# A change to a kernel

A Trainium2 kernel in raw Bass. Each change is traced through the code before it is run; then its result is given, and at the end why.

## The inputs

From the reference program:

~~~python
D_MODEL = 1024
BATCH = 1
SEQ = 256
DEPTH = 1
DEC_BATCH = 8
DEC_SEQ = 8
PAST_LEN = 2048
PAGE_SIZE = 128
D_CONF = D_MODEL
CONF_KERNEL = 31
D_SSM = D_MODEL
SSM_HEAD_DIM = 64
SSM_HEADS = D_SSM // SSM_HEAD_DIM
SSM_GROUPS = 2
SSM_HPG = SSM_HEADS // SSM_GROUPS
SSM_STATE = 128
SSM_CONV = 4
SSD_CHUNK = 128
XBC_DIM = D_SSM + 2 * SSM_GROUPS * SSM_STATE
D_MIX = D_CONF + D_SSM
IN_COLS = 2 * D_CONF + D_SSM + XBC_DIM + SSM_HEADS
MOE_GROUPS = 4
EXPERTS_PER_GROUP = 8
N_EXPERTS = MOE_GROUPS * EXPERTS_PER_GROUP
TOP_K_INNER = 2
D_EXPERT = D_MODEL // 2
EPS = 1e-6
kernel_name = 'hymba_conformer_ssd_hmoe_step'
~~~

The reference program's inputs, by name, type and shape:

~~~text
x_prompt: float32 [1, 256, 1024]
x_sample: float32 [8, 8, 1024]
state_conf_conv: float32 [1, 8, 30, 1024]
state_ssm_conv: float32 [1, 8, 3, 1536]
state_ssm: float32 [1, 8, 16, 64, 128]
ln_mix: float32 [1, 1024]
w_in: float32 [1, 1024, 4624]
conf_dw_w: float32 [1, 31, 1024]
conf_dw_b: float32 [1, 1024]
conf_ln_g: float32 [1, 1024]
conf_ln_b: float32 [1, 1024]
ssm_conv_w: float32 [1, 4, 1536]
ssm_conv_b: float32 [1, 1536]
ssm_dt_bias: float32 [1, 16]
ssm_a_log: float32 [1, 16]
ssm_d: float32 [1, 16]
ssm_norm_g: float32 [1, 1024]
w_out: float32 [1, 2048, 1024]
ln_ffn: float32 [1, 1024]
router_group_w: float32 [1, 1024, 4]
router_group_b: float32 [1, 4]
router_expert_w: float32 [1, 4, 1024, 8]
router_expert_b: float32 [1, 4, 8]
expert_w_gate: float32 [1, 32, 1024, 512]
expert_w_up: float32 [1, 32, 1024, 512]
expert_w_down: float32 [1, 32, 512, 1024]
ln_final: float32 [1024]
~~~

## The kernel

This version passes the check below. Parts that the changes do not touch are left out, as marked.

~~~python
from contextlib import ExitStack
import concourse.bass as bass
from concourse import mybir
ALU = mybir.AluOpType
ACT = mybir.ActivationFunctionType
AX = mybir.AxisListType
F32 = mybir.dt.float32
I32 = mybir.dt.int32
P = 128
D = 1024
KD = D // P
TP = 256
NB, TB = 8, 8
TS = NB * TB
T = TP + TS
TILES = [(0, 128), (128, 128), (256, 64)]
# ... lines 17 to 23 left out
XC_N = XBC // P
C_UA, C_UB, C_Z, C_X, C_DT = 0, D, 2 * D, 3 * D, 3 * D + XBC
# ... lines 26 to 30 left out
NE, EG, NG = 32, 8, 4
FE = 512
CAP = 64
MAXPASS = T // CAP
NC_POOL = 6
BIG = 8192.0
R = 6
UNIT = 4096
UNITS = ["ub0", "ua0", "ub1", "ua1", "x0", "x1", "x2", "z0", "z1", "o0", "o1", "o2", "o3"]
# ... lines 40 to 45 left out
EXPERT = expert_units()
# ... lines 47 to 50 left out
def bank_jobs():
    jobs = [(("xt", r, q), "dve") for r in range(3) for q in range(2)]
    for half in range(2):
        for c0 in (4 * half, 4 * half + 2):
# ... lines 55 to 84 left out
    jobs += [(("yos",), "dve"), (("yoT",), "dve")]
    for c in range(2):
        jobs += [(("sts", c, q), "dve") for q in range(2)]
    jobs += [((name,), "act") for name in ("rms4", "rms14", "rms", "rms1")]
    for c in range(2, NC):
        jobs += [(("sts", c, q), "dve") for q in range(2)]
    jobs += [(("out", 0, q), "dve") for q in range(2)] + [(("out", 1, 0), "dve")]
# ... lines 92 to 98 stand in the diff
N_CONV = J[("ac", 0)]
# ... lines 100 to 108 stand in the diff
    until.update({name: len(JOBS) for name in OUT_JOBS})
    until[("mean",)] = J[("seg", 0, 2)]
    banks, prev, last, held, own = [], [], {}, {}, {}
    b = -1
    for n, (name, _) in enumerate(JOBS):
        for wide in aside.get(n, []):
            k = 3 + OUT_JOBS.index(wide) if wide in OUT_JOBS else fixed.get(wide, (b + 1) % 8)
# ... lines 116 to 131 left out
def moe_jobs():
    tokens = lambda i: [("tokens", (i, h), "xgt", 2 * i + h + 1) for h in range(2)]
    down = lambda i: [("down", 2 * i + j, "yo", 2 * i + j + 1) for j in range(2)]
    jobs = tokens(0)
# ... lines 136 to 140 left out
MOE_JOBS = moe_jobs()
M = {(kind, at): n for n, (kind, at, _, _) in enumerate(MOE_JOBS)}
# ... lines 143 to 146 left out
def build(nc, A, O):
    hn_dram = nc.dram_tensor("hn_scratch", (T, D), F32).ap()
    with ExitStack() as ctx:
        def sb(name, shape, dt=F32):
            return ctx.enter_context(nc.sbuf_tensor(name, shape, dt))
        sems = {}
        def S(name):
            if name not in sems:
                sems[name] = ctx.enter_context(nc.semaphore("s_" + name))
            return sems[name]
        bank = [ctx.enter_context(nc.psum_tensor(f"bank{i}", [P, 512], F32)) for i in range(8)]
        ring = sb("ring", [P, R, UNIT])
        xv = sb("x_v_y", [P, 3 * D + 2 * NC * T])
# ... lines 160 to 170 left out
        zf, vf, xcf, yf = flat(zz), vy[:, 0:NC * T], xcx[:, 0:XC_N * T], vy[:, NC * T:]
        ident = sb("ident", [P, P])
        masks = sb("masks", [P, 5 * P])
        tri, later, before, ones = (masks[:, P * i:P * i + P] for i in range(4))
# ... lines 175 to 180 left out
        lnffn = sb("lnffn", [P, KD])
# ... lines 182 to 235 left out
        hn = vy[:, 0:3 * D].rearrange("p (r d) -> p r d", r=3)
        xgt = zf[:, 0:D].rearrange("p (k s) -> p k s", k=KD)
# ... lines 238 to 250 left out
        at = [UNIT]
        def moe(n):
            at[0] += n
            assert at[0] <= NC * U_W + KD * T
            return ra[:, at[0] - n:at[0]]
# ... lines 256 to 262 stand in the diff
        t32 = r3(moe(3 * NE))
# ... lines 264 to 270 stand in the diff
        slotno = moe(CAP)
        desc4, desc8, tokid, halfrow = moe(NG), moe(EG), moe(3), moe(1)
        cnt, wsl = moe(NE), moe(NE + 1)
        gidx = moe(NE + 2).bitcast(I32)
        gpair = moe(NE // 2).bitcast(I32)
        gtok = moe(NE + 1)
        pair_tok, pair_w = moe(NE // 2), moe(NE // 2)
        gcur = [moe(1).bitcast(I32) for _ in range(2)]
        mcount = moe(1).bitcast(I32)
        wait_word = moe(6)
        tokno = moe(T)
        back = [masks[:, T * b:T * b + T] for b in range(2)]
        gat = moe(D)
# ... lines 284 to 295 stand in the diff
            return slice(TILES[r][0], TILES[r][0] + TILES[r][1])
        def bc(ap, shape):
            return ap.to_broadcast(shape)
        def wait(eng, sem, value):
            if isinstance(value, int) and value <= 0:
                return
            eng.wait_ge(sem, value)
        def wait_apart(eng, sem, value):
            eng.wait_ge(S("ident"), 1)
            eng.wait_ge(sem, value)
        filled = S("filled")
        free = {"act": S("act_read"), "dve": S("dve_read")}
        def take(pe, *name):
            n = J[name]
            if PREV[n] is not None:
                pe.wait_ge(free[JOBS[PREV[n]][1]], RANK[PREV[n]] + 1)
            return bank[BANK[n]]
        def got(eng, *name):
            eng.wait_ge(filled, J[name] + 1)
            return bank[BANK[J[name]]]
# ... lines 316 to 318 left out
        def after_read(eng, *name):
            eng.wait_ge(*read_of(name))
        ring_in = [S(f"ring_in{s}") for s in range(R)]
        def landed(eng, unit):
            n = UNITS.index(unit)
            eng.wait_ge(ring_in[n % R], 16 * (n // R + 1))
            return ring[:, n % R, :]
        mix_slot = [ring[:, (N_MIX + m) % R, :] for m in range(R)]
        e_slot = [xcx[:, 0:UNIT], mix_slot[2], mix_slot[0], mix_slot[3], rb[:, 0:UNIT], mix_slot[1], mix_slot[4],
                  mix_slot[5], ra[:, 0:UNIT], vy[:, D:D + UNIT], xv[:, 0:UNIT]]
        n_slot = len(e_slot)
        expert_in = [S(f"expert_in{s}") for s in range(n_slot)]
        def expert_landed(eng, m, e):
            j = E_AT[m, e]
            if j == n_slot - 2:
                eng.wait_ge(S("tenth_half"), 16)
            if j in (n_slot, n_slot + 1):
                eng.wait_ge(S("first_halves"), 32)
            eng.wait_ge(expert_in[j % n_slot], 16 * (j // n_slot + 1))
            return e_slot[j % n_slot]
        ctx.enter_context(nc.allow_non_contiguous_dma(reason="small parameters and state rows"))
        block = ctx.enter_context(nc.Block())
        w_in = A["w_in"][0].rearrange("(p k) c -> p k c", k=KD)
        w_out = A["w_out"][0].rearrange("(c p) n -> p c n", p=P)
        def expert_src(m, e):
            w = [A["expert_w_gate"], A["expert_w_up"], A["expert_w_down"]][m % 3]
            v = w[0, e] if isinstance(e, int) else w[0, bass.ds(e, 1)].rearrange("e a b -> (e a) b")
            return v.rearrange("(p k) f -> p (k f)", p=P)
        @block.sync
        def _(sp_):
            def load_x(r, sem):
                t0, n = TILES[r]
                src = A["x_prompt"][0, t0:t0 + n, :] if r < 2 else A["x_sample"].rearrange("b t d -> (b t) d")
                sp_.dma_start(xt[0:n, r, :], src).then_inc(sem, 16)
# ... lines 353 to 357 left out
            col = {"ub": C_UB, "ua": C_UA, "x": C_X, "z": C_Z}
            def slot_free(n):
                if n >= R:
                    old = UNITS[n - R]
                    if old == "o3":
                        sp_.wait_ge(filled, J[("outs",)] + 1)
                    elif old[0] == "o":
                        sp_.wait_ge(S("wo_used"), int(old[1]) + 1)
                    else:
                        sp_.wait_ge(filled, J[last[old]] + 1)
            def load_unit(n):
                kind, i = UNITS[n][:-1], int(UNITS[n][-1])
                if kind == "o":
                    dst, src = ring[:, n % R, :].rearrange("p (c n) -> p c n", c=4), w_out[:, 4 * i:4 * i + 4, :]
                else:
                    c0 = col[kind] + 512 * i
                    dst, src = ring[:, n % R, :].rearrange("p (k c) -> p k c", k=KD), w_in[:, :, c0:c0 + 512]
                sp_.dma_start(dst, src).then_inc(ring_in[n % R], 16)
            n_o0 = UNITS.index("o0")
            for n in range(n_o0 + 1):
                slot_free(n)
                load_unit(n)
                if n == 1:
                    ld = lambda dst, src: sp_.dma_start(dst, src).then_inc(S("par_in"), 16)
# ... lines 382 to 390 left out
            def load_expert(j):
                sp_.dma_start(e_slot[j % n_slot], expert_src(*EXPERT[j])).then_inc(expert_in[j % n_slot], 16)
# ... lines 393 to 398 left out
            sp_.wait_ge(filled, J[("seg", 1, 3)] + 1)
# ... lines 400 to 407 left out
            sp_.wait_ge(filled, J[("yos",)] + 1)
# ... lines 409 to 414 left out
            for c in range(NC):
# ... lines 416 to 423 left out
                if c == 4:
                    slot_free(N_MIX + 3)
                    load_expert(3)
            sp_.wait_ge(filled, J[("sts", NC - 1, 1)] + 1)
            load_x(2, S("x_again"))
            load_expert(4)
            sp_.wait_ge(S("h0_out1"), 64)
            load_expert(5)
# ... lines 432 to 448 stand in the diff
            sp_.wait_ge(S("gu_done"), 1)
            for j in (n_slot, n_slot + 1):
                load_half(j, 1, expert_in[j % n_slot])
            for j in range(n_slot + 2, len(EXPERT)):
                m, e = EXPERT[j - n_slot]
# ... lines 454 to 467 left out
            with sp_.If(over > CAP):
                sp_.wait_ge(S("dn_done"), NE)
                with sp_.Fori(0, MAXPASS - 1) as q:
                    with sp_.Fori(0, NE) as e:
                        sp_.wait_ge(S("sl_next"), q * NE + e + 1)
                        for m in range(3):
                            sp_.dma_start(ring[:, m, :], expert_src(m, e)).then_inc(S("sl_w"), 16)
# ... lines 475 to 485 left out
        def _(pool):
            own = [0]
            def link(ins):
                own[0] += 1
                ins.then_inc(S("pool_own"), 1)
                pool.wait_ge(S("pool_own"), own[0])
# ... lines 492 to 500 left out
            sel = lambda o, pat, op, fill, base, cm: pool.affine_select(
                out=o, in_=o, compare_op=op, fill=fill, base=base, pattern=pat, channel_multiplier=cm)
            sel(ident[:, :], [[-1, P]], ALU.not_equal, 1.0, 0, 1).then_inc(S("ident"), 1)
# ... lines 504 to 528 left out
            def tap(k):
# ... lines 530 to 536 left out
                pool.wait_ge(filled, J[("us", 1)] + 1)
                out = vv[:, :, TP:T].rearrange("p c (b t) -> p c b t", b=NB)
                pool.tensor_tensor(out, acc, tmp4, ALU.add).then_inc(S("conv_s"), 1)
# ... lines 540 to 549 left out
            pool.wait_ge(filled, J[("in", "x", 3)] + 1)
            link(pool.memset(cm, 0.0))
            pool.wait_ge(S("dta"), 1)
            pool.tensor_tensor(smask2, bc(laterb[:, :].unsqueeze(1), [P, H // G, TS]),
                               bc(dta2.unsqueeze(2), [P, H // G, TS]), ALU.mult).then_inc(S("smask2"), 1)
            pool.wait_ge(filled, J[("in", "x", 7)] + 1)
            for r in range(2):
                pool.tensor_tensor(smask[r], bc(later[:, :].unsqueeze(1), [P, H, P]),
                                   bc(dta[:, r, :].unsqueeze(2), [P, H, P]), ALU.mult).then_inc(S("smask"), 1)
# ... lines 559 to 574 left out
            for r in range(2):
                pool.wait_ge(S("dte"), r + 1)
                after_read(pool, "xT", r, 1)
                pool.tensor_tensor(xw[r].rearrange("p (h c) -> p h c", h=H),
                                   xdt[r].rearrange("p (h c) -> p h c", h=H),
                                   bc(dte[:, r, :].unsqueeze(2), [P, H, HD]), ALU.mult).then_inc(S("xw"), 1)
# ... lines 581 to 592 left out
            pool.dma_start(rbias[:, 0:NG], A["router_group_b"].to_broadcast([P, NG])).then_inc(S("wr_in"), 16)
# ... lines 594 to 596 left out
            pool.iota(slotno.rearrange("p (h j i) -> p h j i", h=2, i=2),
                      [[CAP // 2, 2], [1, CAP // 4], [CAP // 4, 2]], base=0,
                      channel_multiplier=0, allow_small_or_imprecise_dtypes=True)
            pool.iota(desc4, [[-1, NG]], base=NG, channel_multiplier=0, allow_small_or_imprecise_dtypes=True)
            pool.iota(desc8, [[-1, EG]], base=EG, channel_multiplier=0, allow_small_or_imprecise_dtypes=True)
            pool.iota(tokid, [[P, 3]], base=-int(BIG), channel_multiplier=1, allow_small_or_imprecise_dtypes=True)
            pool.iota(tokno, [[1, T]], base=0, channel_multiplier=0, allow_small_or_imprecise_dtypes=True)
# ... lines 604 to 623 stand in the diff
                pool.memset(gat[0:CAP, :], 0.0).then_inc(S("sl_next"), 1)
                with pool.Fori(0, MAXPASS - 1) as q:
                    pool.wait_ge(S("sl_idx"), q + 1)
# ... lines 627 to 639 left out
        def _(pe):
# ... lines 641 to 709 left out
            def total(name, quarters):
                after_read(pe, name + "4")
                pe.matmul(take(pe, name)[:, 0:T], ones[:, :], quarters, start=True, stop=True).then_inc(filled, 1)
# ... lines 713 to 865 left out
            for i in range(NB // 2):
                for b in STATE_ORDER[2 * i + 2:2 * i + 4]:
                    states_T(b)
                for g in range(G):
                    for j in range(2):
                        b = STATE_ORDER[2 * i + j]
                        after_read(pe, "h0T", b, g)
                        rows, c0 = TS * g + 32 * j, TS * b + 32 * j
# ... lines 874 to 954 left out
            logits(take(pe, "lg2"), 2).then_inc(filled, 1)
            def residual(r, halves=range(2)):
                n = TILES[r][1]
                pe.wait_ge(S("x2"), r + 1)
                for q in halves:
                    dst = acc[2 * r + q][:, :] if r < 2 else acc[4][TS * q:TS * q + TS, :]
# ... lines 961 to 967 stand in the diff
                k = TILES[r][1]
                return pe.matmul(pt[:, NE * to:NE * (to + n)].rearrange("p (a e) -> p a e", e=NE), m[0:k, :],
                                 bc(aa[0:k, r:r + 1, :], [k, n, NE]), **st)
            counts(ones, 0, 1, 3, start=True, stop=False)
            counts(before, 0, 0, start=False, stop=False)
            counts(before, 1, 1, start=False, stop=False)
# ... lines 974 to 988 stand in the diff
                        ins = pe.matmul(pt[CAP * h:CAP * h + CAP, 0:2 * NE], osel[0:n, w, r, :],
# ... lines 990 to 999 stand in the diff
                    ins = pe.transpose(to[:, P * k:P * k + P], gat[:, 4 * h + k:D:KD], ident[:, :])
                ins.then_inc(S("xg_T"), 1)
            def tokens_T_more():
                for k in range(KD):
                    ins = pe.transpose(b_t[:, CAP * k:CAP * k + CAP], gat[0:CAP, k:D:KD], ident[0:CAP, 0:CAP])
                return ins
            def carry_wait():
                pe.transpose(b_t[:, 0:P], ident[:, :], ident[:, :])
            def gate_up(to, x, wg, wu, first=False):
                for k in range(KD):
# ... lines 1010 to 1015 stand in the diff
                        ins.then_inc(S("gu_half"), 1)
                return ins
            def hidden_T(i):
# ... lines 1019 to 1033 left out
            def down_half(to, x, wd, q):
                for k in range(4):
                    for h in range(2):
                        c0 = D * k + 512 * q + 256 * h
# ... lines 1038 to 1054 left out
            def combine(i, part):
                if part == 0:
                    pe.wait_ge(S("places"), i + 1)
                    pe.wait_ge(S("yo"), 2 * i + 2)
# ... lines 1059 to 1068 stand in the diff
                        combine(i - 1, 0)
                    gate, up = expert_landed(pe, 0, e), expert_landed(pe, 1, e)
                    to = job_free(pe, "gate", e)
                    pe.wait_ge(S("xgt"), 2 * i + 2 if e else 1)
                    gate_up(to, xgt[:, :, own_half[e % 2]], gate, up, first=e == 0).then_inc(S("gu_done"), 1)
                more = i + 1 < NE // 2
# ... lines 1075 to 1081 stand in the diff
                    tokens_T(i + 1, 1)
                if i:
                    combine(i - 1, 2)
                if more:
# ... lines 1086 to 1090 left out
            down_half(job_free(pe, "down", NE - 1), hidt[:, :, own_half[1]], w_down, 0).then_inc(S("dn_half"), 1)
            pe.wait_ge(S("hidt"), NE // 2)
            down_half(job_bank("hidden", NE // 2 - 1), hidt[:, :, own_half[1]], w_down, 1).then_inc(S("dn_done"), 1)
            with pe.If(over > CAP):
# ... lines 1095 to 1101 stand in the diff
                        pe.wait_ge(S("sl_g"), 16 * (n + 1))
                        carry_wait()
                        tokens_T_more().then_inc(S("sl_xT"), 1)
                        pe.wait_ge(S("sl_x"), n + 1)
                        pe.wait_ge(S("sl_w"), 48 * (n + 1))
                        gate_up(b_gu, xgt_more, ring[:, 0, :], ring[:, 1, :]).then_inc(S("sl_gu"), 1)
# ... lines 1108 to 1112 left out
                        to_tokens(back[0][0:CAP, :], yo_more).then_inc(S("sl_back"), 1)
# ... lines 1114 to 1124 left out
        def _(act):
# ... lines 1126 to 1136 left out
            ld = lambda dst, src: act.dma_start(dst, src).then_inc(S("ssm_in"), 16)
# ... lines 1138 to 1143 left out
            def glu_parts(c0):
                for c in (c0, c0 + 1):
                    pt = got(act, "in", "b", c)
                    wait(act, S("glu"), c - 3)
                    act.activation(sig[c % 4], pt[:, 0:T], ACT.Sigmoid).then_inc(free["act"], 1)
                for c in (c0, c0 + 1):
                    pt = got(act, "in", "a", c)
                    wait(act, S("glu"), c - 1)
                    act.activation(uac[c % 2], pt[:, 0:T], ACT.Copy).then_inc(free["act"], 1)
            act.wait_ge(filled, J[("xt", 2, 1)] + 1)
# ... lines 1154 to 1157 left out
            act.activation(par[:, :, :], v[:, :, N_SPAR:], ACT.Copy).then_inc(S("par"), 1)
# ... lines 1159 to 1179 left out
            act.activation(dtr[:, T:T + TS], pt[0:H, TP:T], ACT.Copy).then_inc(free["act"], 1)
# ... lines 1181 to 1191 left out
            for c in range(XC_N):
                pt = got(act, "in", "x", c)
                act.activation(xb[:, c, SH:SH + TP], pt[:, 0:TP], ACT.Copy)
                act.activation(xs[:, c, :], pt[:, TP - SH:T], ACT.Copy).then_inc(free["act"], 1)
# ... lines 1196 to 1211 left out
            def scan_a(r):
                act.activation(dte[:, r, :], got(act, "ac", r)[:, 0:H], ACT.Exp).then_inc(free["act"], 1)
                after_read(act, "ac", r)
                act.sem_inc(S("dte"), 1)
# ... lines 1216 to 1218 left out
            def quarters(name, dst):
                act.activation(dst, got(act, name)[:, 0:T], ACT.Copy, scale=1.0 / 32).then_inc(free["act"], 1)
# ... lines 1221 to 1264 left out
            for q in range(2):
                act.activation(hp[:, 4 * q:4 * q + 4, :], c4(got(act, "st", 0, q)), ACT.Copy).then_inc(free["act"], 1)
# ... lines 1267 to 1275 left out
            for q in range(2):
                act.activation(hpt[:, 4 * q:4 * q + 4, :], c4(got(act, "hpT", q)), ACT.Copy).then_inc(free["act"], 1)
# ... lines 1278 to 1285 left out
            for c, b in enumerate(STATE_ORDER):
# ... lines 1287 to 1289 left out
                act.activation(h0t[c % 4][:, 0:512], pt[:, :], ACT.Copy).then_inc(free["act"], 1)
# ... lines 1291 to 1308 left out
            def normed(r):
                n = TILES[r][1]
                act.wait_ge(S("rinv"), r + 1)
                act.activation(hn[0:n, r, :], xt[0:n, r, :], ACT.Copy, scale=rst[0:n, 3 + r:4 + r])\
                    .then_inc(S("hn"), 1)
            for r, (t0, n) in enumerate(TILES):
                square2(r)
                normed(r)
                act.wait_ge(S("hn"), r + 1)
                act.dma_start(hn_dram[t0:t0 + n, :], hn[0:n, r, :]).then_inc(S("hn_out"), 16)
            act.wait_ge(S("g_in"), 1)
# ... lines 1320 to 1325 stand in the diff
                wait(act, S("hid"), e - 1)
                act.activation(sil[b], job_bank("gate", e)[0:CAP, :], ACT.Silu).then_inc(S("sil"), 1)
            def rows_back(e):
                act.wait_ge(S("dn_done"), e + 1)
                pt = job_bank("down", e)
# ... lines 1331 to 1334 left out
            for i in range(NE // 2):
# ... lines 1336 to 1338 left out
                wait(act, S("dn_done"), 2 * i)
# ... lines 1340 to 1345 left out
            with act.If(over > CAP):
                with act.Fori(0, MAXPASS - 1) as q:
                    with act.Fori(0, NE) as e:
                        n = q * NE + e
                        act.wait_ge(S("sl_gu"), n + 1)
                        act.activation(sil[0], b_gu[0:CAP, :], ACT.Silu).then_inc(S("sl_sil"), 1)
# ... lines 1352 to 1359 left out
            def part(to, of, rows):
# ... lines 1361 to 1382 left out
        def _(dve):
            own = [0]
            def link(ins):
                own[0] += 1
                ins.then_inc(S("dve_own"), 1)
                dve.wait_ge(S("dve_own"), own[0])
            tt_ = lambda out, a, b, op: dve.tensor_tensor(out, a, b, op)
            stt = lambda out, a, s_, b, op0, op1: dve.scalar_tensor_tensor(out=out, in0=a, scalar=s_, in1=b,
# ... lines 1391 to 1397 left out
            def x_gain(r):
                n = TILES[r][1]
                for q in range(2):
                    pt = got(dve, "xt", r, q)
                    v = pt[:, :].rearrange("p (k t) -> p k t", k=4)[:, :, 0:n]
                    tt_(ht[:, 4 * q:4 * q + 4, toks(r)], v,
                        bc(lnmix[:, 4 * q:4 * q + 4].unsqueeze(2), [P, 4, n]), ALU.mult).then_inc(free["dve"], 1)
# ... lines 1405 to 1411 left out
            def conv(src, dst, w, bias_row, taps, chunks, ready, sem, step, between=None):
                n = 0
                for c0 in range(0, chunks, 2):
# ... lines 1415 to 1417 left out
                    for k in range(taps):
                        for c in (c0, c0 + 1):
                            v, acc = src[:, c, k:k + TP], bank[6 + c % 2][:, 0:TP]
                            o = acc if k < taps - 1 else dst[:, c, 0:TP]
                            if k == 0:
                                wait(dve, sem, c - 1)
                                ins = dve.tensor_scalar(o, v, w[:, c, 0:1], w[:, c, bias_row:bias_row + 1],
                                                        ALU.mult, ALU.add)
                            else:
                                dve.wait_ge(step, n if k == taps - 1 and c > c0 else n - 1)
# ... lines 1428 to 1431 left out
                            else:
                                ins.then_inc(sem, 1)
            d48 = dtk[:, :, :].rearrange("p r h -> p (r h)")
            def softplus(c0):
                if c0 == 4:
# ... lines 1437 to 1440 left out
                    stt(sp[:, 0, :], d48, -1.0, d48, ALU.mult, ALU.max).then_inc(S("dt_abs"), 1)
# ... lines 1442 to 1471 left out
            dve.sem_inc(S("v_mean"), 1)
            c4 = lambda t: t[:, :].rearrange("p (c i) -> p c i", c=4)
            def scan_in(r):
                for q in range(2):
                    pt = got(dve, "xT", r, q)
                    tt_(xdt[r][:, 512 * q:512 * q + 512].rearrange("p (h c) -> p h c", h=8),
                        pt[:, :].rearrange("p (h c) -> p h c", h=8),
                        bc(dtk[:, r, 8 * q:8 * q + 8].unsqueeze(2), [P, 8, HD]), ALU.mult).then_inc(free["dve"], 1)
                pt = got(dve, "bc", r)
                dve.tensor_copy(bt[r], pt[:, 0:G * NS])
                tt_(cbm[r], pt[:, 256:512].rearrange("p (g i) -> p g i", g=G),
                    bc(tri[:, :].unsqueeze(1), [P, G, P]), ALU.mult).then_inc(free["dve"], 1)
# ... lines 1484 to 1498 left out
            tt_(vv[:, :, :], vv[:, :, :], bc(lnr.unsqueeze(1), [P, NC, T]), ALU.mult).then_inc(S("v_norm"), 1)
            h8 = lambda t: t.rearrange("p (h c) -> p h c", h=8)
            pt = got(dve, "xT2")
            tt_(h8(xdt2), h8(pt[:, :]), bc(dtk2.unsqueeze(2), [P, 8, HD]), ALU.mult).then_inc(free["dve"], 1)
# ... lines 1503 to 1507 left out
            tt_(seg2, seg2, bc(cbm2.unsqueeze(1), [P, 8, TS]), ALU.mult).then_inc(S("mdone"), 1)
            after_read(dve, "ac2")
            tt_(h8(xw2), h8(xdt2), bc(dte2.unsqueeze(2), [P, 8, HD]), ALU.mult).then_inc(S("xw2"), 1)
# ... lines 1511 to 1520 left out
            dve.sem_inc(S("hp_done"), 1)
# ... lines 1522 to 1525 left out
            for q in range(2):
                v = yt[:, 4 * q:4 * q + 4, toks(1)]
                tt_(v, v, c4(got(dve, "yd", 1, q)), ALU.add).then_inc(free["dve"], 1)
# ... lines 1529 to 1538 left out
            tt_(h8(yob), h8(pt[:, :]), bc(eat.unsqueeze(2), [P, 8, HD]), ALU.mult).then_inc(free["dve"], 1)
# ... lines 1540 to 1542 left out
            tt_(v, v, pt[:, :].rearrange("p (k g t) -> p g k t", k=4, g=G), ALU.add).then_inc(free["dve"], 1)
            after_read(dve, "yoT")
            def state_update(c):
# ... lines 1546 to 1553 left out
                dve.sem_inc(S("h0_new"), 1)
# ... lines 1555 to 1572 left out
            def out_add(r, halves):
                for q in halves:
                    pt = got(dve, "out", r, q)
                    v = xt[:, r, 512 * q:512 * q + 512]
                    tt_(v, v, pt[:, :], ALU.add).then_inc(free["dve"], 1)
                if q == 1:
                    after_read(dve, "out", r, 1)
                    dve.sem_inc(S("x2"), 1)
            def out_add_few():
# ... lines 1582 to 1587 left out
                dve.sem_inc(S("x2"), 1)
            def h2_gain(r):
                n = TILES[r][1]
                for q in range(2):
                    pt = got(dve, "h2", r, q)
                    v = pt[:, :].rearrange("p (k t) -> p k t", k=4)[:, :, 0:n]
                    tt_(h2t[:, 4 * q:4 * q + 4, toks(r)], v,
                        bc(lnffn[:, 4 * q:4 * q + 4].unsqueeze(2), [P, 4, n]), ALU.mult).then_inc(free["dve"], 1)
# ... lines 1596 to 1620 left out
            biased("lg2", [2])
            def col(n):
                return cols[:, n, :]
            def wide(n, w):
# ... lines 1625 to 1638 stand in the diff
            link(dve.tensor_reduce(le, t32.rearrange("p r (g e) -> p r e g", g=NG), AX.X, ALU.add))
# ... lines 1640 to 1654 stand in the diff
            tt_(first.rearrange("p u (j s) -> p u j s", j=2), bc(slotno.unsqueeze(1).unsqueeze(1), [P, 3, 2, CAP]),
                bc(first_at.unsqueeze(3), [P, 3, 2, CAP]), ALU.is_equal).then_inc(S("first"), 1)
# ... lines 1657 to 1682 stand in the diff
                dve.tensor_scalar(gidx[:, 0:NE], pt[:, 0:NE], BIG, None, ALU.add)
                dve.tensor_scalar(gtok[:, 0:NE], pt[:, 0:NE], BIG, None, ALU.add)
                return dve.tensor_copy(wsl[:, 0:NE], pt[:, NE:2 * NE])
            def pair_values(pt):
                for j in range(2):
                    rows = slice(CAP * j, CAP * j + CAP)
                    dve.tensor_scalar(pair_tok[rows, :], pt[rows, j:NE:2], BIG, None, ALU.add)
                    ins = dve.tensor_copy(pair_w[rows, :], pt[rows, NE + j:2 * NE:2])
                return ins
            def pair_indices(pt):
                for j in range(2):
                    rows = slice(CAP * j, CAP * j + CAP)
                    ins = dve.tensor_scalar(gpair[rows, 1:], pt[rows, 2 + j:NE:2], BIG, None, ALU.add)
                return ins
# ... lines 1697 to 1712 stand in the diff
                wait(dve, S("hid_T"), i)
                for e in (2 * i, 2 * i + 1):
                    dve.wait_ge(S("sil"), e + 1)
                    tt_(hid[e % 2], sil[e % 2], job_bank("gate", e)[CAP:P, :], ALU.mult).then_inc(S("hid"), 1)
# ... lines 1717 to 1720 left out
                wait(dve, S("added"), i - 1)
# ... lines 1722 to 1734 left out
            half_back(job_bank("down", NE - 1), 0).then_inc(S("yo_half"), 1)
            dve.wait_ge(S("dn_done"), NE)
            half_back(job_bank("hidden", NE // 2 - 1), 1).then_inc(S("yo"), 1)
            over = dve.value_load(mcount[0:1, 0:1], min_val=0, max_val=T)
            with dve.If(over > CAP):
                dve.wait_ge(S("added"), NE // 2 - 1)
                with dve.Fori(0, MAXPASS - 1) as q:
# ... lines 1742 to 1748 stand in the diff
                    with dve.Fori(0, NE) as e:
                        n = q * NE + e
                        dve.wait_ge(S("sl_xT"), n + 1)
                        tokens_more().then_inc(S("sl_x"), 1)
                        dve.wait_ge(S("sl_sil"), n + 1)
                        tt_(hid[0], sil[0], b_gu[CAP:P, :], ALU.mult).then_inc(S("sl_hid"), 1)
# ... lines 1755 to 1763 left out
            def scaled(dst, m, r, gain):
                stt(dst, acc[m][:, :], rst[:, 3 + r:4 + r], gain, ALU.mult, ALU.mult).then_inc(S("y_final"), 1)
# ... lines 1766 to 1785 left out
    arrays, ins, outs = {}, {}, {}
# ... lines 1787 to 1789 left out
        ins[name] = nc.dram_tensor(f"in_{name}", a.shape, mybir.dt.from_np(a.dtype), kind="ExternalInput").ap()
# ... lines 1791 to 1795 left out
~~~

## The check

Each version is built for the chip and then run in the instruction-level simulator with its race detector on. The run must end, and the outputs must be finite and agree with the reference within bounds. A version can fail by a data race, a semaphore race, a deadlock, NaN or inf, wrong values, a read of memory that it has not written, or a refusal by the build. The simulator fills memory that was never written with NaN and refuses most reads of bytes that still belong to an earlier tile.

## Change 1, to the kernel above

~~~diff
--- before.py
+++ after.py
@@ -92,7 +92,7 @@
     jobs += [(("h2", 0, q), "dve") for q in range(2)] + [(("out", 1, 1), "dve")]
     jobs += [(("h2", 1, q), "dve") for q in range(2)] + [(("outs",), "dve")]
     jobs += [(("lg",), "dve")] + [(("h2", 2, q), "dve") for q in range(2)]
-    jobs += [(("lg2",), "dve"), (("rank",), "dve"), (("first",), "dve"), (("slots",), "dve")]
+    jobs += [(("lg2",), "dve"), (("rank",), "dve"), (("sel", 0), "act"), (("sel", 1), "act"), (("slots",), "dve")]
     return jobs
 JOBS = bank_jobs()
 J = {name: n for n, (name, _) in enumerate(JOBS)}
@@ -100,9 +100,9 @@
 OUT_JOBS = [("out", r, q) for r in range(2) for q in range(2)] + [("outs",)]
 def bank_table():
     fixed = {("yos",): 2, ("mean",): 3, ("h2", 2, 0): 1, ("h2", 2, 1): 2, ("lg2",): 0, ("rank",): 1,
-             ("first",): 0, ("slots",): 2}
+             ("sel", 0): 0, ("sel", 1): 2, ("slots",): 2}
     aside = {J[("mean",)]: [("mean",)], J[("h0T", 0, 0)]: [("yos",)], J[("yoT",)]: OUT_JOBS, J[("h2", 0, 0)]: [("lg",)]}
-    for name in (("h2", 2, 0), ("h2", 2, 1), ("lg2",), ("rank",), ("first",), ("slots",)):
+    for name in (("h2", 2, 0), ("h2", 2, 1), ("lg2",), ("rank",), ("sel", 0), ("sel", 1), ("slots",)):
         aside[J[name]] = [name]
     until = {name: J[name] + 1 for name in fixed}
     until[("lg",)] = J[("lg",)] + 1
@@ -256,7 +256,7 @@
         r3 = lambda t: t.rearrange("p (r n) -> p r n", r=3)
         lg = r3(moe(3 * 36))
         ee = moe(2 * 3 * NE).rearrange("p (o u e) -> p o u e", o=2, u=3)
-        tee = moe(2 * 3 * NE).rearrange("p (o u e) -> p o u e", o=2, u=3)
+        tee = zf[:, D:D + 2 * 3 * NE].rearrange("p (o u e) -> p o u e", o=2, u=3)
         aa = r3(moe(3 * NE))
         og, sg4, t4 = (r3(moe(3 * NG)) for _ in range(3))
         le, o1, o2, s8, t8 = (r3(moe(3 * EG)) for _ in range(5))
@@ -264,7 +264,8 @@
         at[0] = UNIT + 1024
         cols = moe(3 * 16).rearrange("p (n r) -> p n r", r=3)
         val = moe(2 * 3 * 2 * NE).rearrange("p (o u c e) -> p o u c e", o=2, u=3, c=2)
-        osel = zf[:, 0:2 * 3 * CAP].rearrange("p (o u s) -> p o u s", o=2, u=3)
+        osel, osel_more = (zf[:, c0:c0 + 2 * 3 * CAP].rearrange("p (o u s) -> p o u s", o=2, u=3)
+                           for c0 in (D + 2 * 3 * NE, 0))
         first = zf[:, 2048:2048 + 3 * P].rearrange("p (u s) -> p u s", u=3)
         first_off, first_at = (zf[:, 2048 + 3 * P + 6 * b:2048 + 3 * P + 6 * b + 6].rearrange("p (u j) -> p u j", u=3)
                                for b in range(2))
@@ -284,12 +285,12 @@
         hid_pair = ra[:, UNIT + 512:UNIT + 1024]
         b_gu, b_t, b_dn = bank[0], bank[1], bank[2]
         def job_bank(kind, at):
-            return bank[M[kind, at] % 3]
+            return bank[(M[kind, at] + 1) % 3]
         def job_free(pe, kind, at):
             n = M[kind, at]
             if n >= 3:
                 pe.wait_ge(S(MOE_JOBS[n - 3][2]), MOE_JOBS[n - 3][3])
-            return bank[n % 3]
+            return bank[(n + 1) % 3]
         acc = bank[3:8]
         M_SSUM, M_G1, M_M1, M_M2, M_E, M_R, M_W1, M_W2, M_S1, M_S2, M_T, M_D = range(12)
         def toks(r):
@@ -432,17 +433,17 @@
             for m in range(4, R):
                 slot_free(N_MIX + m)
                 load_expert(m + 2)
-            sp_.wait_ge(filled, J[("lg2",)] + 1)
-            load_expert(n_slot - 3)
             def load_half(j, h, sem):
                 part = slice(UNIT // 2 * h, UNIT // 2 * h + UNIT // 2)
                 sp_.dma_start(e_slot[j % n_slot][:, part], expert_src(*EXPERT[j])[:, part]).then_inc(sem, 16)
-            sp_.wait_ge(S("hn_out"), 48)
-            load_half(n_slot - 2, 0, S("tenth_half"))
-            sp_.wait_ge(S("gath_begun"), 1)
-            load_half(n_slot - 2, 1, expert_in[n_slot - 2])
+            load_half(n_slot - 2, 1, S("tenth_half"))
+            sp_.wait_ge(filled, J[("lg2",)] + 1)
+            load_expert(n_slot - 3)
             sp_.wait_ge(S("kept"), 1)
             load_expert(n_slot - 1)
+            sp_.wait_ge(S("hn_out"), 48)
+            sp_.wait_ge(filled, J[("sel", 1)] + 1)
+            load_half(n_slot - 2, 0, expert_in[n_slot - 2])
             sp_.wait_ge(S("gu_half"), 1)
             for j in (n_slot, n_slot + 1):
                 load_half(j, 0, S("first_halves"))
@@ -604,20 +605,16 @@
             pool.memset(halfrow, 0.0)
             pool.memset(gidx, int(BIG)).then_inc(S("rconst"), 1)
             pool.wait_ge(filled, J[("outs",)] + 1)
-            link(pool.memset(gat, 0.0))
             pool.wait_ge(S("hn_out"), 48)
             pool.wait_ge(S("idx"), 1)
             def carry_wait(w):
                 pool.tensor_tensor(wait_word[:, w:w + 1], halfrow, halfrow, ALU.add)
-            for i in range(NE // 2):
-                wait(pool, S("xg_T"), 2 * i)
+            for i in range(1, NE // 2):
+                pool.wait_ge(S("xg_T"), 2 * i)
                 pool.indirect_dma_start(gat, None, hn_dram[:, :],
                                         bass.IndirectOffsetOnAxis(ap=gpair[:, i:i + 1], axis=0),
                                         bounds_check=T - 1, oob_is_err=False).then_inc(S("gath"), 16)
-                if i == 0:
-                    pool.memset(wait_word[:, 0:1], 0.0).then_inc(S("gath_begun"), 1)
-                    pool.wait_ge(S("idx"), 2)
-            pool.wait_ge(S("gath"), 16 * (NE // 2))
+            pool.wait_ge(S("gath"), 16 * (NE // 2 - 1))
             over = pool.value_load(mcount[0:1, 0:1], min_val=0, max_val=T)
             with pool.If(over > CAP):
                 pool.wait_ge(S("xg_T"), NE)
@@ -961,7 +958,8 @@
                     ins = pe.matmul(dst, ident[0:n, 0:n], xt[0:n, r, 512 * q:512 * q + 512], start=True, stop=False)
                 return ins
             residual(0)
-            residual(1, [0])
+            residual(1)
+            residual(2).then_inc(S("kept"), 1)
             pe.wait_ge(S("chosen"), 1)
             pt = take(pe, "rank")
             def counts(m, r, to, n=1, **st):
@@ -974,15 +972,16 @@
             counts(ones, 1, 2, 2, start=False, stop=False)
             counts(before, 2, 2, start=False, stop=False)
             counts(ones, 2, 3, start=False, stop=True).then_inc(filled, 1)
-            residual(2)
+            pe.wait_ge(S("hn"), 3)
             pe.wait_ge(S("first"), 1)
-            pt = take(pe, "first")
-            for r in range(3):
-                n = TILES[r][1]
-                ins = pe.matmul(pt[:, 0:1], first[0:n, r, :], tokid[0:n, r:r + 1], start=r == 0, stop=r == 2)
-            ins.then_inc(filled, 1)
-            residual(1, [1]).then_inc(S("kept"), 1)
-            def slot_values(pt):
+            for h in range(2):
+                pt = take(pe, "sel", h)
+                for r in range(3):
+                    n = TILES[r][1]
+                    ins = pe.matmul(pt[:, :], first[0:n, r, :], hn[0:n, r, 512 * h:512 * h + 512],
+                                    start=r == 0, stop=r == 2)
+                ins.then_inc(filled, 1)
+            def slot_values(pt, osel):
                 for n_, (r, w) in enumerate([(r, w) for r in range(3) for w in range(2)]):
                     n = TILES[r][1]
                     for h in range(2):
@@ -990,10 +989,6 @@
                                         val[0:n, w, r, :, :].rearrange("p c e -> p (c e)"),
                                         start=n_ == 0, stop=n_ == 5)
                 return ins
-            pe.wait_ge(S("osel"), 1)
-            slot_values(take(pe, "slots")).then_inc(filled, 1)
-            after_read(pe, "first")
-            pe.wait_ge(free["act"], len([1 for _, who in JOBS if who == "act"]))
             def tokens_T(i, h):
                 to = job_free(pe, "tokens", (i, h))
                 for k in range(4):
@@ -1010,6 +1005,8 @@
                     st = dict(start=k == 0, stop=k == KD - 1)
                     if first and k == 4:
                         pe.wait_ge(S("xgt"), 2)
+                        pe.wait_ge(S("osel"), 1)
+                        slot_values(take(pe, "slots"), osel).then_inc(filled, 1)
                     pe.matmul(to[0:CAP, :], x[:, k, :], wg[:, FE * k:FE * k + FE], **st)
                     ins = pe.matmul(to[CAP:P, :], x[:, k, :], wu[:, FE * k:FE * k + FE], **st)
                     if first and k == 3:
@@ -1059,10 +1056,10 @@
                 ins = to_tokens(back[i % 2], yo_of, (PARTS[:3], PARTS[3:5], PARTS[5:])[part])
                 if part == 2:
                     ins.then_inc(S("added"), 1)
-            pe.wait_ge(S("gath"), 16)
+            after_read(pe, "rank")
+            after_read(pe, "sel", 1)
             for h in range(2):
                 tokens_T(0, h)
-            after_read(pe, "slots")
             for i in range(NE // 2):
                 for e in (2 * i, 2 * i + 1):
                     if i and e % 2:
@@ -1075,7 +1072,9 @@
                 if i:
                     combine(i - 1, 1)
                 if more:
-                    pe.wait_ge(S("gath"), 16 * (i + 2))
+                    if i == 0:
+                        after_read(pe, "slots")
+                    pe.wait_ge(S("gath"), 16 * (i + 1))
                     tokens_T(i + 1, 0)
                 hidden_T(i)
                 if more:
@@ -1095,7 +1094,7 @@
                 pe.wait_ge(S("yo"), NE)
                 with pe.Fori(0, MAXPASS - 1) as q:
                     pe.wait_ge(S("sl_osel"), q + 1)
-                    slot_values(b_gu).then_inc(S("sl_slots"), 1)
+                    slot_values(b_gu, osel_more).then_inc(S("sl_slots"), 1)
                     wait_apart(pe, S("sl_idx"), q + 1)
                     with pe.Fori(0, NE) as e:
                         n = q * NE + e
@@ -1320,6 +1319,8 @@
             act.activation(sg4[:, :, :], sg4[:, :, :], ACT.Exp).then_inc(S("g_exp"), 1)
             act.wait_ge(S("e_in"), 1)
             act.activation(cols[:, M_E, :], cols[:, M_D, :], ACT.Exp).then_inc(S("e_exp"), 1)
+            for h in range(2):
+                act.activation(gat[:, 512 * h:512 * h + 512], got(act, "sel", h)[:, :], ACT.Copy).then_inc(free["act"], 1)
             def silu(e):
                 b = e % 2
                 act.wait_ge(S("gu_done"), e + 1)
@@ -1625,14 +1626,12 @@
                 return bc(cols[:, n, :].unsqueeze(2), [P, 3, w])
             def first_max(vals, w, mx, out, desc, tmp_):
                 link(dve.tensor_reduce(col(mx), vals, AX.X, ALU.max))
-                for r in range(3):
-                    ins = stt(tmp_[:, r, :], vals[:, r, :], col(mx)[:, r:r + 1], desc, ALU.is_equal, ALU.mult)
-                link(ins)
+                link(tt_(tmp_, vals, wide(mx, w), ALU.is_equal))
+                link(tt_(tmp_, tmp_, bc(desc.unsqueeze(1), [P, 3, w]), ALU.mult))
                 link(dve.tensor_reduce(col(M_T), tmp_, AX.X, ALU.max))
                 link(tt_(out, tmp_, wide(M_T, w), ALU.is_equal))
             groups = lg[:, :, 0:NG]
             first_max(groups, NG, M_SSUM, og, desc4, t4)
-            tt_(sg4, groups, wide(M_SSUM, NG), ALU.subtract).then_inc(S("g_in"), 1)
             by_group = lambda t: t.rearrange("p r (g e) -> p r g e", g=NG)
             of_group = bc(og.unsqueeze(3), [P, 3, NG, EG])
             link(tt_(by_group(t32), by_group(lg[:, :, NG:]), of_group, ALU.mult))
@@ -1640,15 +1639,17 @@
             first_max(le, EG, M_M1, o1, desc8, s8)
             link(stt(le, o1, -3.0e38, le, ALU.mult, ALU.add))
             first_max(le, EG, M_M2, o2, desc8, s8)
-            tt_(col(M_D), col(M_M2), col(M_M1), ALU.subtract).then_inc(S("e_in"), 1)
             in_group = lambda t: bc(t.unsqueeze(2), [P, 3, NG, EG])
             link(tt_(s8, o1, o2, ALU.add))
             tt_(by_group(aa), in_group(s8), of_group, ALU.mult).then_inc(S("chosen"), 1)
+            tt_(sg4, groups, wide(M_SSUM, NG), ALU.subtract).then_inc(S("g_in"), 1)
+            tt_(col(M_D), col(M_M2), col(M_M1), ALU.subtract).then_inc(S("e_in"), 1)
             for w, oo in enumerate((o1, o2)):
                 ins = tt_(by_group(ee[:, w]), in_group(oo), of_group, ALU.mult)
             link(ins)
+            dve.wait_ge(S("chosen"), 1)
+            dve.tensor_scalar(first_off, aa[:, :, 0:2], -BIG, BIG, ALU.mult, ALU.add).then_inc(S("first_off"), 1)
             places_of = cols[:, M_S1:M_S2 + 1, :]
-            dve.tensor_scalar(first_off, aa[:, :, 0:2], -BIG, BIG, ALU.mult, ALU.add).then_inc(S("first_off"), 1)
             pt = got(dve, "rank")
             dve.wait_ge(S("first_off"), 1)
             link(tt_(first_at, r3(pt[:, 0:3 * NE])[:, :, 0:2], first_off, ALU.add))
@@ -1657,26 +1658,29 @@
             dve.tensor_copy(cnt, pt[:, 3 * NE:4 * NE])
             tt_(tee, ee, bc(r3(pt[:, 0:3 * NE]).unsqueeze(1), [P, 2, 3, NE]), ALU.mult).then_inc(free["dve"], 1)
             tt_(val[:, :, :, 0, :], ee, bc(tokid.unsqueeze(1).unsqueeze(3), [P, 2, 3, NE]), ALU.mult)
+            after_read(dve, "rank")
+            link(dve.tensor_reduce(places_of, tee, AX.X, ALU.add))
+            def slot_select(osel):
+                return tt_(osel.rearrange("p o u s -> p (o u) s"), bc(slotno.unsqueeze(1), [P, 6, CAP]),
+                           bc(places_of.rearrange("p n r -> p (n r)").unsqueeze(2), [P, 6, CAP]), ALU.is_equal)
+            slot_select(osel)
             dve.wait_ge(S("g_exp"), 1)
             link(dve.tensor_reduce(col(M_G1), sg4, AX.X, ALU.add))
-            pt = got(dve, "first")
-            dve.tensor_scalar(gpair[:, 0:1], pt[:, 0:1], BIG, None, ALU.add).then_inc(S("idx"), 1)
             link(dve.reciprocal(col(M_G1), col(M_G1)))
             dve.wait_ge(S("e_exp"), 1)
             link(dve.tensor_scalar(col(M_R), col(M_E), 1.0, None, ALU.add))
             link(dve.reciprocal(col(M_R), col(M_R)))
             link(tt_(col(M_W1), col(M_G1), col(M_R), ALU.mult))
             link(tt_(col(M_W2), col(M_W1), col(M_E), ALU.mult))
-            tt_(val[:, :, :, 1, :], ee, bc(cols[:, M_W1:M_W2 + 1, :].unsqueeze(3), [P, 2, 3, NE]), ALU.mult)
-            after_read(dve, "rank")
-            link(dve.tensor_reduce(places_of, tee, AX.X, ALU.add))
-            def slot_select():
-                return tt_(osel.rearrange("p o u s -> p (o u) s"), bc(slotno.unsqueeze(1), [P, 6, CAP]),
-                           bc(places_of.rearrange("p n r -> p (n r)").unsqueeze(2), [P, 6, CAP]), ALU.is_equal)
-            slot_select().then_inc(S("osel"), 1)
-            dve.wait_ge(S("idx"), 1)
-            dve.sem_inc(free["dve"], 1)
-            after_read(dve, "first")
+            tt_(val[:, :, :, 1, :], ee, bc(cols[:, M_W1:M_W2 + 1, :].unsqueeze(3), [P, 2, 3, NE]), ALU.mult)\
+                .then_inc(S("osel"), 1)
+            def tokens(i, h):
+                dve.wait_ge(S("xg_T"), 2 * i + h + 1)
+                src = job_bank("tokens", (i, h))
+                tt_(xgt[:, 4 * h:4 * h + 4, :], src[:, :].rearrange("p (k s) -> p k s", k=4),
+                    bc(lnffn[:, 4 * h:4 * h + 4].unsqueeze(2), [P, 4, P]), ALU.mult).then_inc(S("xgt"), 1)
+            for h in range(2):
+                tokens(0, h)
             link(dve.tensor_reduce(cols[:, M_T, 0:1], cnt, AX.X, ALU.max))
             dve.tensor_copy(mcount, cols[:, M_T, 0:1]).then_inc(S("count_ready"), 1)
             def slot_indices(pt):
@@ -1697,16 +1701,9 @@
             pair_indices(got(dve, "slots")).then_inc(S("idx"), 1)
             slot_indices(got(dve, "slots"))
             pair_values(got(dve, "slots")).then_inc(free["dve"], 1)
-            def tokens(i, h):
-                dve.wait_ge(S("xg_T"), 2 * i + h + 1)
-                src = job_bank("tokens", (i, h))
-                tt_(xgt[:, 4 * h:4 * h + 4, :], src[:, :].rearrange("p (k s) -> p k s", k=4),
-                    bc(lnffn[:, 4 * h:4 * h + 4].unsqueeze(2), [P, 4, P]), ALU.mult).then_inc(S("xgt"), 1)
             def tokens_more():
                 return tt_(xgt_more, b_t[:, :].rearrange("p (k s) -> p k s", k=KD),
                            bc(lnffn[:, :].unsqueeze(2), [P, KD, CAP]), ALU.mult)
-            for h in range(2):
-                tokens(0, h)
             def places(b, tok, w):
                 return dve.tensor_scalar(back[b], tokno, tok, w, ALU.is_equal, ALU.mult)
             for i in range(NE // 2):
@@ -1742,7 +1739,7 @@
                     dve.wait_ge(S("sl_next"), q * NE + 1)
                     dve.tensor_scalar(places_of, places_of, -float(CAP), None, ALU.add).then_inc(S("sl_own"), 1)
                     dve.wait_ge(S("sl_own"), q + 1)
-                    slot_select().then_inc(S("sl_osel"), 1)
+                    slot_select(osel_more).then_inc(S("sl_osel"), 1)
                     dve.wait_ge(S("sl_slots"), q + 1)
                     slot_indices(b_gu).then_inc(S("sl_idx"), 1)
                     wait_apart(dve, S("sl_idx"), q + 1)
~~~

### Trace

1. The diff in order:
- `bank_jobs`: job `first` (DVE) becomes `("sel", 0)` and `("sel", 1)` (ACT). `bank_table` gives them banks 0 and 2; `slots` stays in bank 2.
- `tee` moves from `moe` to `zf` columns 1024 to 1215. `osel` moves to `zf` 1216 to 1599, and `osel_more` takes `zf` 0 to 383.
- `job_bank` and `job_free` rotate by one: `(n + 1) % 3`.
- SP: half 1 of slot 9 loads early. `load_expert(n_slot - 1)` now stands before the `hn_out` wait, and half 0 of slot 9 after `("sel", 1)`.
- Pool: the `gat` memset, gather 0, `gath_begun` and the wait `idx` 2 go. Gathers run from 1 to 15.
- PE: all residuals and `kept` move before `rank`. `first` times `hn` fills two banks, and `slot_values` moves inside the first `gate_up`.
- ACT copies both `sel` banks into `gat`.
- DVE: `first_max` is rewritten, several operations move, `tokens(0, h)` comes earlier, and the `gpair[:, 0:1]` value goes.

2. Banks. `MOE_JOBS` starts with tokens (0,0) and (0,1), so n=0 takes bank 1 and n=1 takes bank 2. Gate 0, if it is n=2, takes bank 0. Before them stand `rank` in bank 1, `sel 0` in bank 0 and `sel 1` in bank 2. PE runs `after_read(pe, "rank")` and `after_read(pe, "sel", 1)` before `tokens_T(0, h)`. ACT copies `sel 0` before `sel 1`, so the second read covers bank 0 too. Those two lines settle the three hand-overs.

3. Does `slots` in bank 2 overwrite tokens (0,1)? `slot_values(take(pe, "slots"), osel)` follows `pe.wait_ge(S("xgt"), 2)`, so DVE has already read both halves. The gate group is open at k=4 in bank 0, while `slots` starts in bank 2. The Trainium skill's PSUM page limits a `first_mm` clear to its own 2 KiB bank, so the gate's partial sum survives. The next job in bank 2 is n=4, and the list between is left out. If it is tokens (1,0), then `if i == 0: after_read(pe, "slots")` stands in front of it.

4. Can the new order form a cycle? PE at k=4 needs `osel`, which DVE increments on the `val[..., 1, :]` product. That needs `g_exp` and `e_exp`, which ACT issues before its `sel` copies. `g_in` and `e_in` now follow `chosen`, and they need nothing from PE. ACT also needs the two `sel` fills, and PE reaches them after `hn` 3 and `first`. DVE then waits for `xg_T` 1 and 2, which PE gives before `gate_up`. The chain runs one way, with no cycle in the printed lines.

5. Gathers. `gath` now totals 16 × 15, and Pool waits for `16 * (NE // 2 - 1)` = 240. For i=0 PE waits for 16 before tokens (1,0). For i=7 it waits for 128, which is gathers 1 to 8. For i=14 it waits for 240. Gather 1 waits for `xg_T` 2, so PE has read pair 0. `idx` now reaches 1 from `pair_indices`, which fills columns 1 and up. Column 0 is no longer read by the gather loop.

6. Is `gat` fully written without the memset? `sel` is `first[0:n, r, :]` transposed times `hn`, with 128 output rows. A slot that no token chose has an all-zero column of `first`, so its row is zero. Two ACT copies of `[P, 512]` cover all 1024 columns. Rows skipped in later gathers keep finite data. The ACT operands are fp32, with PSUM read and SBUF written, which is legal.

7. `zf` overlaps. `xgt` covers 0 to 1023, `tee` 1024 to 1215, `osel` 1216 to 1599 and `first` from 2048, so they are disjoint. DVE may therefore write `xgt` before PE reads `osel`. Other tenants of `zf` between 1024 and 2047 stand in left-out lines and are not judged.

8. SP and `hn`. Where do slots 9 and 10 lie? `xv` has 3·1024 + 2·8·320 = 8192 columns. `e_slot[9]` is `vy[:, D:D + UNIT]`, so `vy` needs at least 5120 columns. As a view of the tensor named `x_v_y`, it then starts no later than column 3072. Its definition is left out, but the name, `vf`, `yf` and these lengths fix it. `hn[:, 0, :]` is `vy[:, 0:1024]`, which is `xv` columns 3072 to 4095. `e_slot[10]` is `xv[:, 0:4096]`, so `load_expert(n_slot - 1)` overwrites `xt` and all of `hn` tile 0.

9. What orders that load now? SP runs `sp_.wait_ge(filled, J[("lg2",)] + 1)`, `load_expert(n_slot - 3)`, `sp_.wait_ge(S("kept"), 1)` and `load_expert(n_slot - 1)`. The lines `sp_.wait_ge(S("hn_out"), 48)` and the `("sel", 1)` wait come only after it. `kept` is incremented by `residual(2).then_inc(S("kept"), 1)`, ahead of `pe.wait_ge(S("chosen"), 1)`, of the `rank` matmuls, and of the new reads.

10. Reader one: after `kept`, PE waits for `hn` 3 and `first`, then runs `pe.matmul(pt[:, :], first[0:n, r, :], hn[0:n, r, 512 * h:512 * h + 512], ...)` with r=0, for h=0 and h=1. These reads of `hn` tile 0 come after the increment that releases the DMA, and nothing makes SP wait for them. `first` still needs `chosen`, the routing chain on DVE, `rank` and its read, so there is a long stretch in which the DMA can land.

11. Reader two: ACT's `normed(r)` reads `xt` and writes `hn`, and `act.dma_start(hn_dram[t0:t0 + n, :], hn[0:n, r, :])` reads `hn`. `residual` waits only for `x2`, and nothing printed in `kept`'s chain waits for `hn`. The former order held `hn_out` 48 before the load, which covered both; that cover is gone. The Trainium skill's DMA page gives the completion semaphore as the ordering an author has, and none is used here.

12. Do earlier SP waits help? They end with `lg2` filled, which precedes the `sel` jobs on PE. Half 1 of slot 9 is `vy` 3072 to 5119, clear of `hn`, and half 0 (`vy` 1024 to 3071, `hn` tiles 1 and 2) correctly waits for both. Only slot 10 is exposed, on tile 0.

13. Weighing. Banks, semaphore counts and `gat` coverage close where the lines are printed. The load of expert slot 10 over `hn` tile 0 is unordered with the two `sel` matmul groups on every schedule, and also with ACT's use of `xt` and `hn`. Wrong values could follow, since weights would replace token rows, but the race detector should meet the unordered write and read first. The forecast is a data race.

Verdict before the run: it fails with a data race (chance of passing: 4 in 100).

### Result

The version failed with a data race.

~~~text
RaceCondition: Single-core race (core 0)
WRITE(x_v_y) without proper synchronization with prior op READ(x_v_y) which is Activation instruction #181, but this WRITE is only synchronized with Activation instructions through #180. The current op is SDMA packets on HWDGE queue of SP (qSPDynamicHW) engines 0,1,2,3,4,5,6,7,8,9,10,11,12,13,14,15 (#56 on engine 0).
Prior Instruction I-3836 : ACT Activation wait:S[s_rinv]>=2 out=[dt.float32@x_v_y_set+4096:[[8192, 128], [1, 1024]]] in=[dt.float32@x_v_y_set+1024:[[8192, 128], [1, 1024]], 0, dt.float32@rst_set+4:[[8, 128], [1, 1]], 0] func=ActivationFunctionType.Copy  update:S[s_hn]++1
Current Instruction I-138 :  SP DMACopy wait:S[s_kept]>=1 out=[dt.float32@x_v_y_set:[[8192, 128], [1, 4096]]] in=[dt.float32@in_expert_w_down_set+1048576:[[4096, 128], [1, 4096]]] queue=qSPDynamicHW mode=Copy oob_is_err=True cce_op=AluOpType.bypass single_packet=False ant_dge_precooked=True  update:S[s_expert_in10]+=16
~~~

## Trying a fix

Step 11 found this: ACT's #181, `normed(1)`, reads `xt` tile 1 at +1024, inside columns 0 to 4095 that SP's slot 10 load writes after `s_kept` alone. The load must follow `hn_out` 48 and, by step 10, the second `sel` fill.

~~~diff
--- before.py
+++ after.py
@@ -441,8 +441,8 @@
             load_expert(n_slot - 3)
             sp_.wait_ge(S("kept"), 1)
-            load_expert(n_slot - 1)
             sp_.wait_ge(S("hn_out"), 48)
             sp_.wait_ge(filled, J[("sel", 1)] + 1)
             load_half(n_slot - 2, 0, expert_in[n_slot - 2])
+            load_expert(n_slot - 1)
             sp_.wait_ge(S("gu_half"), 1)
             for j in (n_slot, n_slot + 1):
~~~

With the load last, `kept` covers PE's `xt` reads, `hn_out` covers ACT and the stores, and `sel` 1 covers PE's `hn` reads. Every semaphore count stays the same, and the printed `sel` chain needs neither slot 9 nor slot 10, so no cycle appears. The remaining risk is a hidden second fault: `tee` and `osel` may meet other `zf` tenants in left-out lines, or the early half of slot 9 may meet a reader there. A pass is likelier than not. Chance of passing: 82 in 100.

The patched version passed the check.

The run confirms that the fault is gone and that no second fault stops the version; the patched version was not run on a chip. The patch cures the race. It gives up the early slot 10 load, which now waits for `hn_out` 48 and `("sel", 1)`. One reading in the try is too strong: "after `s_kept` alone". SP had also waited for `lg2`, which covers neither ACT's #181 nor the `sel` reads of `hn` tile 0.

## Why change 1 failed

A load that SP issues is safe only if the waits ahead of it, taken together, order it after every earlier access by other engines, and by DMAs of other queues, to the bytes that it overwrites. This comes from the code and the message; the Trainium skill's overview calls unsynced concurrent access to the same memory a real hazard. Before the change, `hn_out` 48 stood ahead of the load, and no `sel` matmul read `hn`.

On a chip, weights could replace `xt` rows or `hn` tile 0 before use (not run).

The trace in hindsight. Step 9 decided it: `kept` releases the load before `hn_out` 48 is awaited. Step 11 named the reported reader, ACT's `normed(r)` reading `xt`. Step 13 put the `sel` matmuls first; that pair is real by the code, but the message names ACT.

Step 12 is false in "Only slot 10 is exposed, on tile 0": `xt` tiles 1 and 2 (columns 1024 to 3071) were exposed too, and the reported read is `xt` tile 1. ACT's `normed(0)` comes before #181, so the message's "through #180" covers its read of `xt` tile 0 and its write of `hn` tile 0. Step 13's "also with ACT's use of `xt` and `hn`" is too wide by that much: it holds for `xt` tiles 1 and 2 and, by the printed code, for the store that reads `hn` tile 0.

The message confirms step 8's 8192 columns and, by `hn` tile 1 at 4096, tile 0 at 3072. The patched version's pass settles, for the simulator, the doubts in steps 3 and 7, which rested on left-out job lines and `zf` tenants.

To carry over. When a load is moved ahead of a semaphore wait, or the increment that releases it moves earlier, list every tenant of the whole destination range and check that the remaining waits together cover every earlier read and write of each tenant, on every engine and by every DMA.
